# ScalarE ordering of the softmax exponentials, the sink exponential and the output-transpose evacuation in the NSA and SWA attention loops

A Trainium2 kernel in raw Bass, reviewed for correctness before it was run.

## The reference

~~~python
import numpy as np
import jax
import jax.numpy as jnp
from jax import lax
D_MODEL = 1024
BATCH = 1
SEQ = 512
DEPTH = 1
HEAD_DIM = 64
N_HEADS_NSA = 8
N_KV_NSA = 2
G_NSA = N_HEADS_NSA // N_KV_NSA
N_HEADS_SWA = 8
N_KV_SWA = 2
G_SWA = N_HEADS_SWA // N_KV_SWA
D_NSA = N_HEADS_NSA * HEAD_DIM
D_SWA = N_HEADS_SWA * HEAD_DIM
D_MIX = D_NSA + D_SWA
N_HEADS_TOTAL = N_HEADS_NSA + N_HEADS_SWA
KV_NSA = N_KV_NSA * HEAD_DIM
KV_SWA = N_KV_SWA * HEAD_DIM
N_NSA_BRANCHES = 3
IN_SPLITS = (D_NSA,) + (KV_NSA,) * (2 * N_NSA_BRANCHES) + (N_HEADS_NSA * N_NSA_BRANCHES, D_SWA, KV_SWA, KV_SWA)
N_IN = sum(IN_SPLITS)
CMP_LEN = 32
CMP_STRIDE = 16
CMP_HIDDEN = 256
SEL_LEN = 64
SEL_TOPK = 16
SEL_CHUNK = 64
NSA_WINDOW = 512
SWA_WINDOW = 128
BLOCK_Q = 128
N_EXPERTS = 16
N_GROUPS = 4
EXPERTS_PER_GROUP = N_EXPERTS // N_GROUPS
TOP_K = 2
D_EXPERT = 512
EPS = 1e-6
NEG_INF = -1e30
ATTN_SCALE = HEAD_DIM ** -0.5
kernel_name = 'hybrid_nsa_swa_sink_grouped_moe_adaln'
def rms_norm(x, gain):
    xf = x.astype(jnp.float32)
    y = xf * lax.rsqrt(jnp.mean(xf * xf, axis=-1, keepdims=True) + EPS)
    return (y * gain.astype(jnp.float32)).astype(x.dtype)
def alibi_slopes(first, count):
    h = jnp.arange(first + 1, first + count + 1, dtype=jnp.float32)
    return jnp.exp2(-8.0 * h / N_HEADS_TOTAL)
def banded_attention(q, k, v, slopes, window, sinks=None):
    B, T, Hkv, G, Dh = q.shape
    n_blk = T // BLOCK_Q
    span = window + BLOCK_Q
    kp = jnp.pad(k, ((0, 0), (window, 0), (0, 0), (0, 0)))
    vp = jnp.pad(v, ((0, 0), (window, 0), (0, 0), (0, 0)))
    q_b = q.reshape(B, n_blk, BLOCK_Q, Hkv, G, Dh).transpose(1, 0, 2, 3, 4, 5)
    dist = np.arange(BLOCK_Q)[:, None] + window - np.arange(span)[None, :]
    in_band = (dist >= 0) & (dist < window)
    dist_f = jnp.asarray(dist, jnp.float32)
    def one_block(args):
        i, qi = args
        ki = lax.dynamic_slice_in_dim(kp, i * BLOCK_Q, span, axis=1)
        vi = lax.dynamic_slice_in_dim(vp, i * BLOCK_Q, span, axis=1)
        s_abs = i * BLOCK_Q - window + jnp.arange(span)
        mask = in_band & (s_abs >= 0)[None, :]
        s = jnp.einsum('bqhgd,bkhd->bhgqk', qi, ki).astype(jnp.float32)
        s = s - slopes[:, :, None, None] * dist_f
        s = jnp.where(mask, s, NEG_INF)
        if sinks is None:
            p = jax.nn.softmax(s, axis=-1)
        else:
            sink = sinks.astype(jnp.float32)[:, :, None, None]
            m = jnp.maximum(jnp.max(s, axis=-1, keepdims=True), sink)
            e = jnp.exp(s - m)
            p = e / (jnp.sum(e, axis=-1, keepdims=True) + jnp.exp(sink - m))
        return jnp.einsum('bhgqk,bkhd->bqhgd', p.astype(vi.dtype), vi)
    o = lax.map(one_block, (jnp.arange(n_blk), q_b))
    return o.transpose(1, 0, 2, 3, 4, 5).reshape(B, T, Hkv, G, Dh)
def nsa_compressed(q, k, v, pos_k, pos_v, w1k, w2k, w1v, w2v, k_gain, slopes):
    B, T, Hkv, G, Dh = q.shape
    n_cmp = (T - CMP_LEN) // CMP_STRIDE + 1
    idx = np.arange(n_cmp)[:, None] * CMP_STRIDE + np.arange(CMP_LEN)[None, :]
    def compress(z, pos, w1, w2):
        blk = z[:, idx] + pos[None, None, :, None, :]
        blk = blk.transpose(0, 1, 3, 2, 4).reshape(B, n_cmp, Hkv, CMP_LEN * Dh)
        return jax.nn.gelu(blk @ w1) @ w2
    kc = rms_norm(compress(k, pos_k, w1k, w2k), k_gain)
    vc = compress(v, pos_v, w1v, w2v)
    dist = np.arange(T)[:, None] - idx[:, -1][None, :]
    valid = dist >= 0
    s = jnp.einsum('bthgd,bnhd->bthgn', q, kc).astype(jnp.float32)
    s = s - slopes[None, None, :, :, None] * jnp.asarray(dist, jnp.float32)[None, :, None, None, :]
    s = jnp.where(valid[None, :, None, None, :], s, NEG_INF)
    row_valid = jnp.asarray(valid.any(-1), jnp.float32)[None, :, None, None, None]
    p = jax.nn.softmax(s, axis=-1) * row_valid
    o = jnp.einsum('bthgn,bnhd->bthgd', p.astype(vc.dtype), vc)
    return o, p
def nsa_selected(q, k, v, p_cmp, slopes):
    B, T, Hkv, G, Dh = q.shape
    n_cmp = p_cmp.shape[-1]
    n_sel = T // SEL_LEN
    top = min(SEL_TOPK, n_sel)
    cs = np.arange(n_cmp) * CMP_STRIDE
    ss = np.arange(n_sel) * SEL_LEN
    overlap = np.clip(np.minimum(cs[:, None] + CMP_LEN, ss[None, :] + SEL_LEN)
                      - np.maximum(cs[:, None], ss[None, :]), 0, None) / CMP_LEN
    imp = jnp.einsum('bthgn,nj->bthj', p_cmp, jnp.asarray(overlap, jnp.float32))
    cur = np.arange(T) // SEL_LEN
    j = np.arange(n_sel)
    forced = (j[None, :] == 0) | (j[None, :] == cur[:, None]) | (j[None, :] == cur[:, None] - 1)
    future = j[None, :] > cur[:, None]
    imp = jnp.where(forced[None, :, None, :], 1e9, jnp.where(future[None, :, None, :], NEG_INF, imp))
    _, sel = lax.top_k(imp, top)
    k_blocks = k.reshape(B, n_sel, SEL_LEN, Hkv, Dh).transpose(0, 3, 1, 2, 4)
    v_blocks = v.reshape(B, n_sel, SEL_LEN, Hkv, Dh).transpose(0, 3, 1, 2, 4)
    n_chunk = T // SEL_CHUNK
    q_c = q.reshape(B, n_chunk, SEL_CHUNK, Hkv, G, Dh).transpose(1, 0, 3, 2, 4, 5)
    sel_c = sel.reshape(B, n_chunk, SEL_CHUNK, Hkv, top).transpose(1, 0, 3, 2, 4)
    b_ix = jnp.arange(B)[:, None, None, None]
    h_ix = jnp.arange(Hkv)[None, :, None, None]
    within = jnp.arange(SEL_LEN)
    def one_chunk(args):
        ci, qi, si = args
        kg = k_blocks[b_ix, h_ix, si]
        vg = v_blocks[b_ix, h_ix, si]
        t_q = ci * SEL_CHUNK + jnp.arange(SEL_CHUNK)
        s_pos = si[..., None] * SEL_LEN + within
        dist = (t_q[None, None, :, None, None] - s_pos).astype(jnp.float32)[:, :, :, None]
        s = jnp.einsum('bhcgd,bhcnkd->bhcgnk', qi, kg).astype(jnp.float32)
        s = s - slopes[None, :, None, :, None, None] * dist
        s = jnp.where(dist >= 0, s, NEG_INF).reshape(B, Hkv, SEL_CHUNK, G, top * SEL_LEN)
        p = jax.nn.softmax(s, axis=-1)
        vflat = vg.reshape(B, Hkv, SEL_CHUNK, top * SEL_LEN, Dh)
        return jnp.einsum('bhcgm,bhcmd->bhcgd', p.astype(vflat.dtype), vflat)
    o = lax.map(one_chunk, (jnp.arange(n_chunk), q_c, sel_c))
    return o.transpose(1, 0, 3, 2, 4, 5).reshape(B, T, Hkv, G, Dh)
def hybrid_mixer(u, w_in, w_out, q_gain_n, k_gain_n, pos_k, pos_v, w1k, w2k, w1v, w2v,
                 q_gain_s, k_gain_s, sinks, beta_n, beta_s):
    B, T, _ = u.shape
    parts = jnp.split(u @ w_in, np.cumsum(IN_SPLITS)[:-1].tolist(), axis=-1)
    q_n, k_c, v_c, k_sl, v_sl, k_w, v_w, gate_logits, q_s, k_s, v_s = parts
    def kv_n(z):
        return z.reshape(B, T, N_KV_NSA, HEAD_DIM)
    def kv_s(z):
        return z.reshape(B, T, N_KV_SWA, HEAD_DIM)
    slopes_swa = alibi_slopes(0, N_HEADS_SWA).reshape(N_KV_SWA, G_SWA)
    slopes_nsa = alibi_slopes(N_HEADS_SWA, N_HEADS_NSA).reshape(N_KV_NSA, G_NSA)
    q_n = rms_norm(q_n.reshape(B, T, N_KV_NSA, G_NSA, HEAD_DIM), q_gain_n) * ATTN_SCALE
    o_cmp, p_cmp = nsa_compressed(q_n, kv_n(k_c), kv_n(v_c), pos_k, pos_v, w1k, w2k, w1v, w2v,
                                  k_gain_n[0], slopes_nsa)
    o_slc = nsa_selected(q_n, rms_norm(kv_n(k_sl), k_gain_n[1]), kv_n(v_sl), p_cmp, slopes_nsa)
    o_win = banded_attention(q_n, rms_norm(kv_n(k_w), k_gain_n[2]), kv_n(v_w), slopes_nsa, NSA_WINDOW)
    g = jax.nn.sigmoid(gate_logits.reshape(B, T, N_KV_NSA, G_NSA, N_NSA_BRANCHES))
    o_nsa = (g[..., 0:1] * o_cmp + g[..., 1:2] * o_slc + g[..., 2:3] * o_win).reshape(B, T, D_NSA)
    q_s = rms_norm(q_s.reshape(B, T, N_KV_SWA, G_SWA, HEAD_DIM), q_gain_s) * ATTN_SCALE
    o_swa = banded_attention(q_s, rms_norm(kv_s(k_s), k_gain_s), kv_s(v_s), slopes_swa, SWA_WINDOW,
                             sinks.reshape(N_KV_SWA, G_SWA)).reshape(B, T, D_SWA)
    merged = jnp.concatenate([rms_norm(o_nsa, beta_n), rms_norm(o_swa, beta_s)], axis=-1)
    return merged @ w_out
def grouped_moe(u, w_router, w1, w3, w2):
    B, T, D = u.shape
    xt = u.reshape(B * T, D)
    aff = jax.nn.softmax((xt @ w_router).astype(jnp.float32), axis=-1)
    group_score = lax.top_k(aff.reshape(-1, N_GROUPS, EXPERTS_PER_GROUP), TOP_K)[0].sum(-1)
    g_sel = jnp.argmax(group_score, axis=-1)
    in_group = (jnp.arange(N_EXPERTS) // EXPERTS_PER_GROUP)[None, :] == g_sel[:, None]
    top_w, top_i = lax.top_k(jnp.where(in_group, aff, -1.0), TOP_K)
    top_w = top_w / jnp.sum(top_w, axis=-1, keepdims=True)
    gate = jnp.sum(jax.nn.one_hot(top_i, N_EXPERTS, dtype=jnp.float32) * top_w[..., None], axis=1)
    gate = gate.astype(xt.dtype)
    y = jnp.zeros_like(xt)
    for e in range(N_EXPERTS):
        h = jax.nn.silu(xt @ w1[e]) * (xt @ w3[e])
        y = y + gate[:, e:e + 1] * (h @ w2[e])
    return y.reshape(B, T, D)
def setup_inputs(seed: int = 0) -> dict:
    key = jax.random.key(seed)
    ks = jax.random.split(key, 28)
    L = DEPTH
    def nrm(k, shape, scale):
        return jax.random.normal(k, shape, jnp.float32) * scale
    def gain(k, shape):
        return 1.0 + 0.05 * jax.random.normal(k, shape, jnp.float32)
    return {
        'x': nrm(ks[0], (BATCH, SEQ, D_MODEL), 1.0),
        'c': nrm(ks[1], (BATCH, D_MODEL), 1.0),
        'w_router': nrm(ks[2], (D_MODEL, N_EXPERTS), D_MODEL ** -0.5),
        'ada_w': nrm(ks[3], (L, D_MODEL, 6 * D_MODEL), 0.5 * D_MODEL ** -0.5),
        'ada_b': nrm(ks[4], (L, 6 * D_MODEL), 0.01),
        'norm1_g': gain(ks[5], (L, D_MODEL)),
        'norm2_g': gain(ks[6], (L, D_MODEL)),
        'w_in': nrm(ks[7], (L, D_MODEL, N_IN), D_MODEL ** -0.5),
        'w_out': nrm(ks[8], (L, D_MIX, D_MODEL), D_MIX ** -0.5),
        'nsa_q_gain': gain(ks[9], (L, HEAD_DIM)),
        'nsa_k_gain': gain(ks[10], (L, N_NSA_BRANCHES, HEAD_DIM)),
        'cmp_pos_k': nrm(ks[11], (L, CMP_LEN, HEAD_DIM), 0.1),
        'cmp_pos_v': nrm(ks[12], (L, CMP_LEN, HEAD_DIM), 0.1),
        'cmp_w1_k': nrm(ks[13], (L, CMP_LEN * HEAD_DIM, CMP_HIDDEN), (CMP_LEN * HEAD_DIM) ** -0.5),
        'cmp_w2_k': nrm(ks[14], (L, CMP_HIDDEN, HEAD_DIM), CMP_HIDDEN ** -0.5),
        'cmp_w1_v': nrm(ks[15], (L, CMP_LEN * HEAD_DIM, CMP_HIDDEN), (CMP_LEN * HEAD_DIM) ** -0.5),
        'cmp_w2_v': nrm(ks[16], (L, CMP_HIDDEN, HEAD_DIM), CMP_HIDDEN ** -0.5),
        'swa_q_gain': gain(ks[17], (L, HEAD_DIM)),
        'swa_k_gain': gain(ks[18], (L, HEAD_DIM)),
        'swa_sinks': nrm(ks[19], (L, N_HEADS_SWA), 0.5),
        'beta_nsa': gain(ks[20], (L, D_NSA)),
        'beta_swa': gain(ks[21], (L, D_SWA)),
        'moe_w1': nrm(ks[22], (L, N_EXPERTS, D_MODEL, D_EXPERT), D_MODEL ** -0.5),
        'moe_w3': nrm(ks[23], (L, N_EXPERTS, D_MODEL, D_EXPERT), D_MODEL ** -0.5),
        'moe_w2': nrm(ks[24], (L, N_EXPERTS, D_EXPERT, D_MODEL), D_EXPERT ** -0.5),
    }
def reference(x, c, w_router, ada_w, ada_b, norm1_g, norm2_g, w_in, w_out, nsa_q_gain, nsa_k_gain,
              cmp_pos_k, cmp_pos_v, cmp_w1_k, cmp_w2_k, cmp_w1_v, cmp_w2_v, swa_q_gain, swa_k_gain,
              swa_sinks, beta_nsa, beta_swa, moe_w1, moe_w3, moe_w2):
    cond = jax.nn.silu(c)
    for l in range(DEPTH):
        mod = (cond @ ada_w[l] + ada_b[l])[:, None, :]
        sh1, sc1, g1, sh2, sc2, g2 = jnp.split(mod, 6, axis=-1)
        u = rms_norm(x, norm1_g[l]) * (1.0 + sc1) + sh1
        x = x + g1 * hybrid_mixer(u, w_in[l], w_out[l], nsa_q_gain[l], nsa_k_gain[l],
                                  cmp_pos_k[l], cmp_pos_v[l], cmp_w1_k[l], cmp_w2_k[l],
                                  cmp_w1_v[l], cmp_w2_v[l], swa_q_gain[l], swa_k_gain[l],
                                  swa_sinks[l], beta_nsa[l], beta_swa[l])
        u = rms_norm(x, norm2_g[l]) * (1.0 + sc2) + sh2
        x = x + g2 * grouped_moe(u, w_router, moe_w1[l], moe_w3[l], moe_w2[l])
    return x
_drawn_inputs = setup_inputs
def setup_inputs(seed=0):
    import zlib
    import numpy as np
    out = dict(_drawn_inputs(seed))
    spreads = {}
    factors = {'ada_b': 3.165,
     'nsa_q_gain': 4.93,
     'nsa_k_gain': 6.705,
     'cmp_pos_k': 5.502,
     'swa_q_gain': 7.367,
     'swa_k_gain': 3.879,
     'swa_sinks': 25.968,
     'beta_nsa': 3.974,
     'beta_swa': 3.806}
    for name, (base, spread) in spreads.items():
        noise = np.random.default_rng([zlib.crc32(name.encode()), seed]).standard_normal(out[name].shape)
        drawn = base * np.exp(spread * noise) if base else spread * noise
        out[name] = jnp.asarray(drawn.astype(out[name].dtype))
    for name, factor in factors.items():
        out[name] = (out[name] * factor).astype(out[name].dtype)
    return out
~~~

## The kernel before

This version passed the check below.

Parts that the change does not touch are left out, as marked.

~~~python
from contextlib import ExitStack
import concourse.bass as bass
from concourse import mybir
ALU = mybir.AluOpType
ACT = mybir.ActivationFunctionType
AX = mybir.AxisListType
F32 = mybir.dt.float32
BF16 = mybir.dt.bfloat16
I32 = mybir.dt.int32
U32 = mybir.dt.uint32
P = 128
T, D = 512, 1024
TT = T // P
KD = D // P
DH = 64
HN, HS, KV = 8, 8, 2
GQ = HN // KV
AUG = DH + 2
CMP_LEN, CMP_STRIDE, CMP_HID = 32, 16, 256
NC = (T - CMP_LEN) // CMP_STRIDE + 1
SWA_WINDOW = 128
NE, NG, EPG, DE = 16, 4, 4, 512
EPS = 1e-6
NEG = -1e30
C_QN, C_KC, C_VC, C_KSL, C_VSL, C_KW, C_VW, C_GATE, C_QS, C_KS, C_VS = (
    0, 512, 640, 768, 896, 1024, 1152, 1280, 1304, 1816, 1944)
N_IN = 2072
W_GROUPS = [(0, 512), (512, 512), (1024, 280), (1304, 512), (1816, 256)]
R_QN, R_QS, R_KSL, R_KW, R_KS, N_R = 0, 8, 16, 18, 20, 22
MAXB = (2 * T) // P + NE - 1
def decoder_layer(nc, x, c, w_router, ada_w, ada_b, norm1_g, norm2_g, w_in, w_out, nsa_q_gain, nsa_k_gain,
# ... lines 32 to 36 left out
    with ctx:
        def sb(name, shape, dt=F32):
            return ctx.enter_context(nc.sbuf_tensor(name, shape, dt))
        def sem(name):
            return ctx.enter_context(nc.semaphore(name))
# ... lines 42 to 57 left out
        pos_col = sb("pos_col", [P, CMP_LEN])
        sinks = sb("sinks", [P, HS])
        ident = sb("ident", [P, P])
        identb = sb("identb", [P, P], BF16)
# ... lines 62 to 86 left out
        qT = view(at, 2, T)
        probs = view(at, 4, T)
        probsT = view(at, 2, T)
        zT = probs.rearrange("p a b -> p (a b)")[:, 0:2 * T].rearrange("p (a b) -> p a b", a=2)
        kchat = view(at, KV, AUG)
        assert at[0] <= 6144
# ... lines 93 to 117 left out
        rowok = sb("rowok", [P, TT])
        nmax = sb("nmax", [P, 4, 2])
        sums = sb("sums", [P, 4, 2])
        fac = sb("fac", [P, 4, 2])
        esink = sb("esink", [P, 4, 2])
        kcss = sb("kcss", [P, 4])
        cmp_w1 = ring[:, 0, 0:CMP_LEN * CMP_HID].rearrange("p (l n) -> p l n", l=CMP_LEN)
# ... lines 125 to 142 left out
        S2 = [ctx.enter_context(nc.psum_tensor(f"score{i}", [P, 2, 512], F32)) for i in range(2)]
        banks = [S2[0][:, 0, :], S2[0][:, 1, :], S2[1][:, 0, :], S2[1][:, 1, :]]
        banks += [ctx.enter_context(nc.psum_tensor(f"bank{i}", [P, 512], F32))[:, :] for i in range(4, 8)]
# ... lines 146 to 170 left out
        n_ew = sem("n_ew")
        n_o = sem("n_o")
        w_w = sem("w_w")
        s_pj = sem("s_pj")
# ... lines 175 to 231 left out
        w_s = sem("w_s")
        w_m = sem("w_m")
        w_p = sem("w_p")
        w_es = sem("w_es")
        w_pt = sem("w_pt")
# ... lines 237 to 276 left out
        win_t = w_in[0].rearrange("(k p) n -> p k n", p=P)
        def REST(eng, body, last=GQ):
            with eng.Fori(1, last) as i:
                body(i, False)
        KSRC = [(C_KSL, R_KSL, 2), (C_KW, R_KW, 3), (C_KS, R_KS, 5)]
        V_COL = {0: C_VSL, 1: C_VW, 2: C_VS}
# ... lines 283 to 289 left out
        N_SMALL = 16 * (9 + 6)
        @block.sync
        def _(sp):
# ... lines 293 to 295 left out
            for b in range(2):
                half = slice(b * GQ * DH, (b + 1) * GQ * DH)
                sp.dma_start(vrow[24:28, b * DH:(b + 1) * DH], beta_nsa[0, half].rearrange("(i d) -> i d", d=DH)).then_inc(s_small, 16)
                sp.dma_start(vrow[28:32, b * DH:(b + 1) * DH], beta_swa[0, half].rearrange("(i d) -> i d", d=DH)).then_inc(s_small, 16)
# ... lines 300 to 320 left out
            sp.wait_ge(s_kcv, 1)
            for g in range(2):
                for b in range(2):
                    rows = w_out[0, g * 512 + b * 256:g * 512 + (b + 1) * 256, :]
                    sp.dma_start(w_out_sb[b * DH:(b + 1) * DH, 4 * g:4 * g + 4, :], rows.rearrange("(i d) n -> d i n", d=DH)).then_inc(s_wo, 16)
            def load_expert(e, b):
                for m, w in enumerate((moe_w1, moe_w3, moe_w2)):
                    sp.dma_start(exp_w[b][m], w[0, bass.ds(e, 1)].rearrange("a (k p) n -> p (a k) n", p=P)).then_inc(e_w[b], 16)
            sp.wait_ge(w_pv, 16)
            load_expert(0, 0)
            sp.wait_ge(o_pj, 2 * TT)
            load_expert(1, 1)
            with sp.Fori(1, NE // 2) as n:
                for b in range(2):
                    sp.wait_ge(e_py, n * 16 + (8 * b - 8))
                    load_expert(n * 2 + b, b)
            for i in range(2 * TT):
                sp.wait_ge(o_fin, i + 1)
                sp.dma_start(out_t[:, i // 2, (i % 2) * 512:(i % 2 + 1) * 512], y[:, i // 2, (i % 2) * 512:(i % 2 + 1) * 512]).then_inc(s_out, 16)
            sp.wait_ge(s_out, 16 * 2 * TT)
            if taps:
                sp.dma_start(taps['t_x2'].rearrange("(i p) n -> p i n", p=P), x_sb[:]).then_inc(s_out, 16)
                sp.dma_start(taps['t_aff'].rearrange("(i p) n -> p i n", p=P), aff).then_inc(s_out, 16)
                sp.wait_ge(s_out, 16 * 2 * TT + 32)
        @block.scalar
        def _(act):
            def step(ins):
                step.n += 1
                ins.then_inc(s_act, 1)
                act.wait_ge(s_act, step.n)
            step.n = 0
            gains = [nsa_q_gain[0:1], nsa_k_gain[0, 0:1], nsa_k_gain[0, 1:2], nsa_k_gain[0, 2:3], swa_q_gain[0:1], swa_k_gain[0:1]]
            for n, g in enumerate(gains):
                act.dma_start(gain_row[n:n + 1, 0:DH], g).then_inc(s_small, 16)
            act.dma_start(sinks[:], swa_sinks.broadcast_to([P, HS])).then_inc(s_sinks, 16)
            for g in range(2):
                act.wait_ge(s_acc0, g + 1)
                act.dma_start(acc[0:1, g, :], ada_b[0:1, g * 2048:(g + 1) * 2048]).then_inc(s_ada_b, 16)
            act.wait_ge(s_cols, 1)
            nc.scalar.activation(cond_e[:], vcol[:, 0:8], ACT.Exp, scale=-1.0).then_inc(s_ce, 1)
            act.wait_ge(s_x, 16)
            for i in range(TT):
                nc.scalar.activation(norm_x[:, i, :], x_sb[:, i, :], ACT.Square, accum_out=ssq[:, i:i + 1]).then_inc(s_ssq, 1)
            act.wait_ge(s_modc, 1)
            for k in range(1, KD, 2):
                act.wait_ge(s_tr, k + 1)
                nc.scalar.activation(featT[:, k, :], banks[k % 4][:], ACT.Identity, scale=mod_col[:, k:k + 1],
                                     bias=mod_col[:, 8 + k:9 + k]).then_inc(s_u_a, 1)
            for g, (c0, n) in enumerate(W_GROUPS):
                for i in range(1, TT, 2):
                    act.wait_ge(s_pj, g * TT + i + 1)
                    lo = 0
                    if g == 1:
                        lo = 2 * P
                        nc.scalar.activation(swap_kv(proj[:, i, C_KC:C_KC + lo], True), swap_kv(banks[4 + i][:, 0:lo], False), ACT.Copy)
                    nc.scalar.activation(proj[:, i, c0 + lo:c0 + n], banks[4 + i][:, lo:n], ACT.Copy).then_inc(s_pje_a, 1)
                act.wait_ge(s_pje_v, 2 * (g + 1))
                act.wait_ge(s_pje_a, 2 * (g + 1))
                at0, c1, w1 = [(0, C_QN, 512), (0, C_KSL, 128), (512, C_KW, 128), (2048, C_QS, 512), (1024, C_KS, 128)][g]
                if g == 1:
                    act.wait_ge(s_hred, 1)
                nc.scalar.activation(sqf[:, at0:at0 + TT * w1].rearrange("p (i n) -> p i n", i=TT), proj[:, :, c1:c1 + w1],
                                     ACT.Square).then_inc(s_sq, 1)
                if g + 3 < len(W_GROUPS):
                    act.wait_ge(s_pj, (g + 1) * TT)
                    c1, n1 = W_GROUPS[g + 3]
                    act.dma_start(w_stage[:, g % 3, :, 0:n1], win_t[:, :, c1:c1 + n1]).then_inc(s_win[g % 3], 16)
            nc.scalar.activation(gates[:], proj[:, :, C_GATE:C_GATE + 3 * HN], ACT.Exp, scale=-1.0).then_inc(s_gexp, 1)
            for n in range(6):
                act.wait_ge(s_kt, n + 1)
                nc.scalar.activation(kT[0:AUG, n, :], banks[n % 2][0:AUG, :], ACT.Copy,
                                     scale=gain_col[:, KSRC[n // 2][2]:KSRC[n // 2][2] + 1]).then_inc(s_kT, 1)
            for n in range(2):
                act.wait_ge(s_zt, n + 1)
                nc.scalar.activation(zT[:, n, :], banks[2 + n][:], ACT.Copy).then_inc(s_zT, 1)
            act.wait_ge(s_hid, 1)
            half = 2 * KV * NC
            for n in range(2):
                nc.scalar.activation(hidT[:, n * half:(n + 1) * half], banks[4 + n][:, 0:half], ACT.Gelu_apprx_tanh).then_inc(s_gelu, 1)
            act.wait_ge(s_kcc, 1)
            for v in range(KV):
                nc.scalar.activation(scr[0:NC, :], kc[0:NC, v, :], ACT.Square, accum_out=kcss[0:NC, v:v + 1]).then_inc(s_kcsq, 1)
                act.wait_ge(s_kcsq, v + 1)
            act.wait_ge(s_kct, 1)
            nc.scalar.activation(kcT[0:AUG, :, :], banks[6][0:AUG, 0:KV * NC].rearrange("p (a n) -> p a n", a=KV), ACT.Copy,
                                 scale=gain_col[:, 1:2]).then_inc(s_kcT, 1)
            def queries_T(i, b, qt, qT_sem, gain):
                act.wait_ge(qt, 2 * i + b + 1)
                nc.scalar.activation(qT[0:AUG, b, :], banks[7][0:AUG, :], ACT.Copy, scale=gain_col[:, gain:gain + 1]).then_inc(qT_sem, 1)
            def out_T(i, chunk, beta, sem):
                nc.scalar.activation(squares[:, bass.ds(i + chunk, 1), :].rearrange("p a n -> p (a n)"), banks[6][:], ACT.Square)
                nc.scalar.activation(featT[:, bass.ds(i + chunk, 1), :].rearrange("p a n -> p (a n)"), banks[6][:], ACT.Copy,
                                     scale=vcol[:, bass.ds(i + beta, 1)]).then_inc(sem, 1)
            def pT_out(g, q, fresh):
                w = P * (q + 1)
                act.wait_ge(n_pt, g + 1)
                if not fresh:
                    act.wait_ge(n_pv, g)
                nc.scalar.activation(probsT[:, 1, 0:w], banks[5][:, 0:w], ACT.Copy).then_inc(n_pT_a, 1)
            def nsa(i, first):
                queries_T(i, 0, n_qt, n_qT, 0)
                queries_T(i, 1, n_qt, n_qT, 0)
                for u in range(8):
                    b, q = u % 2, u // 2
                    w = P * (q + 1)
                    if u == 2:
                        act.wait_ge(n_scx, i + 1)
                        nc.scalar.activation(ecm[:], scm[:], ACT.Exp).then_inc(n_ec, 1)
                    if u == 3 and not first:
                        act.wait_ge(n_pv, 8 * i)
                        out_T(i - 1, 0, 24, n_o)
                    act.wait_ge(n_m, 8 * i + u + 1)
                    if not (first and u < 2):
                        act.wait_ge(n_pt, 8 * i + u - 1)
                    for r in range(2):
                        ins = nc.scalar.activation(probs[:, 2 * b + r, 0:w], S2[b][:, r, 0:w], ACT.Exp,
                                                   bias=nmax[:, b, r:r + 1], accum_out=sums[:, b, r:r + 1])
                    ins.then_inc(n_p, 1)
                    if not (first and u < 2):
                        pT_out(8 * i + u - 2, (u - 2) % 8 // 2, first and u == 2)
                    if u in (5, 6):
                        act.wait_ge(n_pct, 2 * i + u - 4)
                        nc.scalar.activation(pcT[0:NC, :], banks[7][0:NC, :], ACT.Copy).then_inc(n_pcT, 1)
            nsa(0, True)
            REST(act, nsa)
            for g in (30, 31):
                pT_out(g, 3, False)
            act.wait_ge(n_pv, 32)
            out_T(3, 0, 24, n_o)
            def swa_evac(g, fresh):
                act.wait_ge(w_pt, g + 1)
                if not fresh:
                    act.wait_ge(w_pv, g - 1)
                nc.scalar.activation(probsT[:, 1, :], banks[5][:], ACT.Copy).then_inc(w_pT_a, 1)
            def swa(i, first):
                queries_T(i, 0, w_qt, w_qT, 4)
                queries_T(i, 1, w_qt, w_qT, 4)
                for u in range(4):
                    if u == 3 and not first:
                        act.wait_ge(w_pv, 4 * i)
                        out_T(i - 1, 4, 28, w_o)
                    act.wait_ge(w_m, 4 * i + u + 1)
                    nc.scalar.activation(esink[:, u, :], nmax[:, u, 0:2], ACT.Exp, bias=sinks[:, bass.ds(i + GQ * (u % 2), 1)])
                    for q in range(2):
                        ins = nc.scalar.activation(probs[:, u, q * 2 * P:(q + 1) * 2 * P], banks[u][:, q * 2 * P:(q + 1) * 2 * P],
                                                   ACT.Exp, bias=nmax[:, u, q:q + 1], accum_out=sums[:, u, q:q + 1])
                    ins.then_inc(w_p, 1)
                    if u == 3 or (u == 1 and not first):
                        swa_evac(4 * i + u - 2, first)
            swa(0, True)
            REST(act, swa)
            swa_evac(15, False)
            act.wait_ge(w_pv, 16)
            out_T(3, 4, 28, w_o)
            act.wait_ge(o_rs, 1)
            def scaled(j):
                act.wait_ge(o_pj, j + 1)
                if j >= 2:
                    act.wait_ge(o_x, j - 1)
                nc.scalar.activation(o_tmp[:, j % 2, :], banks[2 * (j % 2)], ACT.Copy, scale=orstd[:, j // 2:j // 2 + 1]).then_inc(o_a, 1)
            def squares2(i):
                act.wait_ge(o_x, 2 * i + 2)
                nc.scalar.activation(junk2, x_sb[:, i, :], ACT.Square, accum_out=ssq2[:, i:i + 1]).then_inc(r_sq, 1)
                act.wait_ge(r_sq, i + 1)
            def u2_out(i):
                act.wait_ge(r_tr, i + 1)
                for k in range(4):
                    m = nc.scalar.activation(featT[:, 4 + k, i * P:(i + 1) * P], banks[5 + 2 * (i % 2)][:, k * P:(k + 1) * P],
                                             ACT.Identity, scale=mod_col[:, 20 + k:21 + k], bias=mod_col[:, 28 + k:29 + k])
                m.then_inc(r_ev_a, 1)
            for j in range(2 * TT):
                scaled(j)
                if j % 2 == 1 and j >= 3:
                    squares2((j - 3) // 2)
                if j % 2 == 1 and j >= 5:
                    u2_out((j - 5) // 2)
            squares2(3)
            u2_out(2)
            u2_out(3)
            act.wait_ge(r_lm, 1)
            nc.scalar.activation(aff, aff, ACT.Exp).then_inc(r_ex, 1)
            def hidden(e, f, first):
                act.wait_ge(e_pj, e * 4 + (f + 1))
                if not (first and f < 2):
                    act.wait_ge(e_h, e * 4 + (f - 1))
                nc.scalar.activation(silu[:, f % 2, :], banks[2 * (f % 2)], ACT.Silu).then_inc(e_si, 1)
            for b in range(2):
                for f in range(4):
                    hidden(b, f, b == 0)
            with act.Fori(1, NE // 2) as n:
                for b in range(2):
                    for f in range(4):
                        hidden(n * 2 + b, f, False)
        @block.gpsimd
        def _(pool):
            nc.gpsimd.memset(ident[:], 0.0).then_inc(s_gp, 1)
            nc.gpsimd.memset(acc[:, 0, :], 0.0).then_inc(s_acc0, 1)
            nc.gpsimd.memset(acc[:, 1, :], 0.0).then_inc(s_acc0, 1)
            nc.gpsimd.memset(ones[:], 1.0).then_inc(s_gp, 1)
            nc.gpsimd.memset(gain_row[:, DH:AUG], 1.0).then_inc(s_const, 1)
            nc.gpsimd.memset(minus_half[:], -0.5).then_inc(s_gp, 1)
            pool.wait_ge(s_gp, 3)
            nc.gpsimd.affine_select(out=ident[:], in_=ident[:], compare_op=ALU.not_equal, fill=1.0, base=0,
                                    pattern=[[-1, P]], channel_multiplier=1).then_inc(s_const, 1)
            pool.wait_ge(s_const, 2)
            nc.gpsimd.tensor_copy(identb[:], ident[:]).then_inc(s_const, 1)
            nc.gpsimd.memset(causal[:], 0.0)
            nc.gpsimd.memset(before[:], 0.0)
            nc.gpsimd.memset(allmask[:], NEG)
            nc.gpsimd.memset(cmpmask[:], 0.0)
            nc.gpsimd.memset(rowok[:], 1.0)
            nc.gpsimd.memset(zeros_b[:], 0.0)
            nc.gpsimd.iota(tpos_i[:], pattern=[[P, TT]], base=0, channel_multiplier=1)
            nc.gpsimd.iota(cpos_i[:], pattern=[[0, 1]], base=CMP_LEN - 1, channel_multiplier=CMP_STRIDE).then_inc(s_poolc, 1)
            pool.wait_ge(s_poolc, 1)
            nc.gpsimd.affine_select(out=causal[:], in_=causal[:], compare_op=ALU.is_ge, fill=NEG, base=0,
                                    pattern=[[-1, P]], channel_multiplier=1)
            nc.gpsimd.affine_select(out=before[:], in_=before[:], compare_op=ALU.is_gt, fill=NEG, base=0,
                                    pattern=[[1, P]], channel_multiplier=-1)
            nc.gpsimd.affine_select(out=cmpmask[:], in_=cmpmask[:], compare_op=ALU.is_ge, fill=NEG, base=1 - CMP_LEN,
                                    pattern=[[P, TT], [-CMP_STRIDE, NC]], channel_multiplier=1)
            nc.gpsimd.affine_select(out=rowok[:], in_=rowok[:], compare_op=ALU.is_ge, fill=0.0, base=1 - CMP_LEN,
                                    pattern=[[P, TT]], channel_multiplier=1)
            nc.gpsimd.tensor_copy(tpos[:], tpos_i[:])
            nc.gpsimd.tensor_copy(cpos[:], cpos_i[:]).then_inc(s_poolc, 1)
            pool.wait_ge(s_poolc, 2)
            for h in range(HN + HS):
                slope = (slopes_nsa + slopes_swa)[h]
                nc.gpsimd.memset(augq[:, h, :, 0], slope)
                ins = nc.gpsimd.tensor_scalar(augq[:, h, :, 1], tpos[:], -slope, None, ALU.mult)
            ins.then_inc(s_mask, 1)
            pool.wait_ge(s_ms, 1)
            nc.gpsimd.tensor_tensor(rstd[:], rstd[:], minus_half[:, 0:TT], ALU.pow).then_inc(s_rs, 1)
            pool.wait_ge(s_mod, 1)
            nc.gpsimd.memset(acc[:, 0, :], 0.0).then_inc(s_acc0, 1)
            pool.wait_ge(s_acc0, 3)
            pool.dma_start(acc[0:1, 0, :], ada_b[0:1, 4096:6144]).then_inc(s_ada_b2, 16)
            pool.wait_ge(s_mod, 2)
            nc.gpsimd.memset(pcT[:, :], 0.0)
            nc.gpsimd.memset(vc[:, :, :], 0.0).then_inc(s_pad, 1)
            pool.wait_ge(s_hms, 1)
            nc.gpsimd.tensor_tensor(hrstd[:].rearrange("p i r -> p (i r)"), hrstd[:].rearrange("p i r -> p (i r)"),
                                    minus_half[:], ALU.pow).then_inc(s_hrs, 1)
            pool.wait_ge(s_kcms, 1)
            nc.gpsimd.tensor_tensor(kcss[0:NC, 0:2], kcss[0:NC, 0:2], minus_half[0:NC, 0:2], ALU.pow).then_inc(s_kcrs, 1)
            for k in range(EPG):
                ins = nc.gpsimd.memset(descend[:, k:k + 1], float(EPG - k))
            ins.then_inc(s_desc, 1)
            pool.wait_ge(o_ms, 1)
            nc.gpsimd.tensor_tensor(orstd, orstd, minus_half[:, 0:2 * TT], ALU.pow).then_inc(o_rs, 1)
            for i in range(TT):
                pool.wait_ge(r_ms, i + 1)
                nc.gpsimd.tensor_tensor(rstd2[:, i:i + 1], rstd2[:, i:i + 1], minus_half[:, 0:1], ALU.pow).then_inc(r_rs, 1)
        @block.vector
        def _(dve):
            def step(ins):
                step.n += 1
                ins.then_inc(s_dve, 1)
                dve.wait_ge(s_dve, step.n)
            step.n = 0
# ... lines 581 to 619 left out
            for g, (c0, w) in enumerate(W_GROUPS):
                for i in range(0, TT, 2):
# ... lines 622 to 626 left out
                    nc.vector.tensor_copy(proj[:, i, c0 + lo:c0 + w], banks[4 + i][:, lo:w]).then_inc(s_pje_v, 1)
                    if i == 0 and g > 0:
                        dve.wait_ge(s_sq, g)
                        at0, r0, nh = [(0, R_QN, 8), (0, R_KSL, 2), (512, R_KW, 2), (2048, R_QS, 8)][g - 1]
# ... lines 631 to 651 left out
            for b in range(2):
                nc.vector.tensor_copy(khat[:, b, :, DH], tpos[:])
                ins = nc.vector.memset(khat[:, b, :, DH + 1], 1.0)
            nc.vector.tensor_copy(kchat[0:NC, :, DH], cpos[0:NC, 0:1].broadcast_to([NC, KV]))
            nc.vector.memset(kchat[0:NC, :, DH + 1], 1.0)
# ... lines 657 to 670 left out
            for v in range(KV):
                win = zT[:, v, 0:NC * CMP_STRIDE].rearrange("p (n l) -> p l n", l=CMP_STRIDE)
                win2 = zT[:, v, CMP_STRIDE:CMP_STRIDE + NC * CMP_STRIDE].rearrange("p (n l) -> p l n", l=CMP_STRIDE)
                for half, w in ((0, win), (1, win2)):
                    lo = half * CMP_STRIDE
                    ins = nc.vector.tensor_tensor(blk[:, lo:lo + CMP_STRIDE, v * NC:(v + 1) * NC], w,
                                                  pos_col[:, lo:lo + CMP_STRIDE].unsqueeze(2).broadcast_to([P, CMP_STRIDE, NC]), ALU.add)
            ins.then_inc(s_blk, 1)
            dve.wait_ge(s_kcv, 1)
            b5 = banks[7][0:NC, 0:4 * DH].rearrange("p (a n) -> p a n", a=4)
# ... lines 681 to 687 left out
            for v in range(KV):
                ins = nc.vector.tensor_scalar(kchat[0:NC, v, 0:DH], kc[0:NC, v, :], kcss[0:NC, v:v + 1], None, ALU.mult)
            ins.then_inc(s_kchat, 1)
            def queries(i, b, c0, r0, h0, qhat_sem):
                q = proj[:, :, bass.ds(i * DH + (c0 + b * GQ * DH), DH)]
                nc.vector.scalar_tensor_tensor(out=qhat[:, b, :, 0:DH], in0=q, scalar=DH ** -0.5,
                                               in1=hrstd[:, :, bass.ds(i + (r0 + b * GQ), 1)].broadcast_to([P, TT, DH]),
                                               op0=ALU.mult, op1=ALU.mult)
                nc.vector.tensor_copy(qhat[:, b, :, DH:AUG], augq[:, bass.ds(i + (h0 + b * GQ), 1), :, :].rearrange(
                    "p a i c -> p (a i) c")).then_inc(qhat_sem, 1)
            def chain(ins, sem, base):
                chain.n += 1
                ins.then_inc(sem, 1)
                dve.wait_ge(sem, base + chain.n)
            def gate_cols(i, b, lo, n):
                return gates[:, :, bass.ds(i * 3 + (3 * GQ * b + lo), n)]
            def weigh(i, u, base):
                b, q = u % 2, u // 2
                w = P * (q + 1)
                dve.wait_ge(n_p, 8 * i + u + 1)
                chain(nc.vector.reciprocal(fac[:, b, 0:2], sums[:, b, 0:2]), n_chain, base)
                chain(nc.vector.tensor_tensor(fac[:, b, 0:2], fac[:, b, 0:2], gate_cols(i, b, 1, 2)[:, q, :], ALU.mult), n_chain, base)
                for r in range(2):
                    ins = nc.vector.tensor_scalar(probs[:, 2 * b + r, 0:w], probs[:, 2 * b + r, 0:w], fac[:, b, r:r + 1], None, ALU.mult)
                ins.then_inc(n_w, 1)
            def pT_out(g, q, fresh):
                w = P * (q + 1)
                dve.wait_ge(n_pt, g + 1)
                if not fresh:
                    dve.wait_ge(n_pv, g)
                nc.vector.tensor_copy(probsT[:, 0, 0:w], banks[4][:, 0:w]).then_inc(n_pT_v, 1)
            PER_NSA, PER_SWA = 22, 12
            def nsa(i, first):
                chain.n = 0
                base = PER_NSA * i
                for u in range(8):
# ... lines 724 to 734 left out
                    dve.wait_ge(n_s, 8 * i + u + 1)
                    nc.vector.tensor_reduce(nmax[:, b, 0:2], S2[b][:, :, 0:w], AX.X, ALU.max, negate=True).then_inc(n_m, 1)
                    if u > 0:
                        weigh(i, u - 1, base)
                    if not (first and u < 2):
                        pT_out(8 * i + u - 2, (u - 2) % 8 // 2, first and u == 2)
                    if u == 4:
                        dve.wait_ge(n_ec, i + 1)
                        chain(nc.vector.tensor_reduce(cfac[:], ecm[:], AX.X, ALU.add), n_chain, base)
                        chain(nc.vector.reciprocal(cfac[:], cfac[:]), n_chain, base)
                        for c2 in range(2):
                            ins = nc.vector.tensor_tensor(cfac[:, c2, :], cfac[:, c2, :], gate_cols(i, c2, 0, 1).rearrange(
                                "p i a -> p (i a)"), ALU.mult)
                        chain(ins, n_chain, base)
                        nc.vector.tensor_tensor(ecm[:].rearrange("p b i n -> p (b i) n"), ecm[:].rearrange("p b i n -> p (b i) n"),
                                                cfac[:].rearrange("p b i -> p (b i)").unsqueeze(2).broadcast_to([P, 2 * TT, NC]),
# ... lines 751 to 761 left out
            nsa_then_queries(0, True)
            REST(dve, nsa_then_queries, GQ - 1)
            nsa(GQ - 1, False)
            for b in range(2):
                queries(0, b, C_QS, R_QS, HN, w_qhat)
            for g in (30, 31):
                pT_out(g, 3, False)
            def swa_weigh(i, u, base):
                dve.wait_ge(w_p, 4 * i + u + 1)
                chain(nc.vector.tensor_tensor(fac[:, u, 0:2], sums[:, u, 0:2], esink[:, u, :], ALU.add), w_chain, base)
                chain(nc.vector.reciprocal(fac[:, u, 0:2], fac[:, u, 0:2]), w_chain, base)
                for q in range(2):
                    ins = nc.vector.tensor_scalar(probs[:, u, q * 2 * P:(q + 1) * 2 * P], probs[:, u, q * 2 * P:(q + 1) * 2 * P],
                                                  fac[:, u, q:q + 1], None, ALU.mult)
                ins.then_inc(w_w, 1)
            def swa_evac(g, u, fresh):
                dve.wait_ge(w_pt, g + 1)
                if not fresh:
                    dve.wait_ge(w_pv, g - 1)
                lo = P if u < 2 else 0
                nc.vector.tensor_copy(probsT[:, 0, lo:512], banks[4][:, lo:512]).then_inc(w_pT_v, 1)
            def swa(i, first):
                chain.n = 0
                base = PER_SWA * i
                for u in range(4):
                    b = u % 2
                    dve.wait_ge(w_s, 4 * i + u + 1)
                    chain(nc.vector.tensor_reduce(nmax[:, u, 0:2], banks[u][:].rearrange("p (q n) -> p q n", q=2), AX.X, ALU.max),
                          w_chain, base)
                    nc.vector.tensor_scalar(nmax[:, u, 0:2], nmax[:, u, 0:2], sinks[:, bass.ds(i + GQ * b, 1)], -1.0,
                                            ALU.max, ALU.mult).then_inc(w_m, 1)
                    if u > 0:
                        swa_weigh(i, u - 1, base)
                    if u == 2 or (u == 0 and not first):
                        swa_evac(4 * i + u - 2, (u - 2) % 4, first)
                swa_weigh(i, 3, base)
# ... lines 798 to 803 left out
            swa_then_queries(0, True)
            REST(dve, swa_then_queries, GQ - 1)
            swa(GQ - 1, False)
            swa_evac(14, 2, False)
            dve.wait_ge(n_o, GQ)
            dve.wait_ge(w_o, GQ)
            for n in range(1, 4):
                nc.vector.tensor_tensor(squares[:, 4, :], squares[:, 4, :], squares[:, 4 + n, :], ALU.add).then_inc(o_sq, 1)
# ... lines 812 to 838 left out
            for j in range(2 * TT):
                residual1(j)
                if j % 2 == 1 and j >= 3:
                    norm2((j - 3) // 2)
                if j % 2 == 1 and j >= 5:
                    u2_out((j - 5) // 2)
            norm2(3)
            u2_out(2)
            u2_out(3)
            def ch(ins):
                chain(ins, r_chain, 0)
            def g4(v):
                return v.rearrange("p i (g e) -> p (i g) e", e=EPG)
# ... lines 852 to 884 left out
            def expert(e, first):
                for f in range(4):
                    dve.wait_ge(e_si, e * 4 + (f + 1))
                    if f == 0 and not first:
                        dve.wait_ge(e_py, e * 8)
                    nc.vector.tensor_tensor(hT[:, f, :], silu[:, f % 2, :], banks[2 * (f % 2) + 1], ALU.mult).then_inc(e_h, 1)
                for j in range(8):
                    i, h = j // 2, slice((j % 2) * 512, (j % 2 + 1) * 512)
                    dve.wait_ge(e_py, e * 8 + (j + 1))
                    b = banks[4 + j % 4]
                    g = gate[:, i, bass.ds(e, 1)]
                    if first:
                        nc.vector.tensor_scalar(y[:, i, h], b, g, None, ALU.mult).then_inc(e_ya, 1)
# ... lines 898 to 912 left out
        def _(pe):
# ... lines 914 to 1008 left out
            def clear_out(o_sem, i, first):
                if not first:
                    pe.wait_ge(o_sem, i)
                for b in range(2):
                    nc.tensor.matmul(banks[6][b * DH:(b + 1) * DH, :], zeros_b[:, 0:DH], zeros_b[:], start=True, stop=False,
                                     skip_group_check=True)
            def nsa_T(g, q, b, fresh):
                pe.wait_ge(n_w, g + 1)
                if not fresh:
                    pe.wait_ge(n_pT_v, g)
                    pe.wait_ge(n_pT_a, g)
                for r in range(2):
                    for k in range(q + 1):
                        m = nc.tensor.transpose(banks[4 + r][:, k * P:(k + 1) * P], probs[:, 2 * b + r, k * P:(k + 1) * P], ident[:])
                m.then_inc(n_pt, 1)
            def nsa_PV(g, q, b):
# ... lines 1025 to 1032 left out
            def nsa(i, first):
                queries_T(i, 0, n_qhat, n_qT, n_qt)
                queries_T(i, 1, n_qhat, n_qT, n_qt)
                for u in range(8):
                    b, q = u % 2, u // 2
                    w = P * (q + 1)
                    if u < 2:
                        pe.wait_ge(n_qT, 2 * i + b + 1)
                    if not (first and u < 2):
                        pe.wait_ge(n_p, 8 * i + u - 1)
                    for r in range(2):
# ... lines 1044 to 1053 left out
                    if u == 3:
                        clear_out(n_o, i, first)
                    if not (first and u < 3):
                        nsa_PV(8 * i + u - 3, (u - 3) % 8 // 2, (u - 3) % 2)
                    if not (first and u < 2):
                        nsa_T(8 * i + u - 2, (u - 2) % 8 // 2, b, first and u == 2)
                    if u >= 6:
                        pe.wait_ge(n_pcT, 2 * i + u - 5)
# ... lines 1062 to 1075 left out
            def swa_T(i, u, first):
                v = (u - 2) % 4
                pe.wait_ge(w_w, 4 * i + u - 1)
                if not first:
                    pe.wait_ge(w_pT_v if v % 2 == 0 else w_pT_a, 2 * i + (u - 2) // 2)
                for k in range(1 if v < 2 else 0, 4):
                    m = nc.tensor.transpose(banks[4 + v % 2][:, k * P:(k + 1) * P], probs[:, v, k * P:(k + 1) * P], ident[:])
                m.then_inc(w_pt, 1)
            def swa_PV(i, u):
# ... lines 1085 to 1094 left out
            def swa(i, first):
                queries_T(i, 0, w_qhat, w_qT, w_qt)
                queries_T(i, 1, w_qhat, w_qT, w_qt)
                for u in range(4):
                    b, p = u % 2, u // 2
                    if u < 2:
                        pe.wait_ge(w_qT, 2 * i + b + 1)
                    if not first:
                        pe.wait_ge(w_p, 4 * i + u - 3)
                    S = banks[u]
                    for q in (2 * p, 2 * p + 1):
# ... lines 1106 to 1115 left out
                    if u == 3:
                        if first:
                            pe.wait_ge(n_o, GQ)
                        clear_out(w_o, i, first)
                    if u == 3 or not first:
                        swa_PV(i, u)
                    if u >= 2 or not first:
                        swa_T(i, u, first)
            pe.wait_ge(n_p, 8 * GQ)
            swa(0, True)
            REST(pe, swa)
# ... lines 1127 to 1131 left out
            pe.wait_ge(o_sq, 6)
            pe.wait_ge(w_qT, 2 * GQ)
            for g in range(2):
                for i in range(TT):
# ... lines 1136 to 1138 left out
            pe.wait_ge(s_wo, 64)
            pe.wait_ge(w_p, 16)
            pe.wait_ge(n_o, GQ)
            pe.wait_ge(w_o, GQ)
            def out_project(j):
                i, h = j // 2, slice((j % 2) * 512, (j % 2 + 1) * 512)
# ... lines 1145 to 1168 left out
            for j in range(2 * TT):
                out_project(j)
                if j % 2 == 1 and j >= 5:
                    x_hat_T((j - 5) // 2)
            pe.wait_ge(s_wr, 16)
# ... lines 1174 to 1180 left out
            def expert(e, b, n, first):
                pe.wait_ge(e_w[b], 48 if n is None else n * 48 + 48)
                w1, w3, w2 = exp_w[b]
                for f in range(4):
                    if not (first and f < 2):
                        pe.wait_ge(e_h, e * 4 + (f - 1))
                    elif f == 0:
# ... lines 1188 to 1193 left out
                for j in range(8):
                    i, h = j // 2, slice((j % 2) * 512, (j % 2 + 1) * 512)
                    if j == 0:
                        pe.wait_ge(e_h, e * 4 + 4)
                    if not (first and j < 4):
                        pe.wait_ge(e_ya, e * 8 + (j - 3))
                    for f in range(4):
# ... lines 1201 to 1207 left out
_INS = ['x', 'c', 'w_router', 'ada_w', 'ada_b', 'norm1_g', 'norm2_g', 'w_in', 'w_out', 'nsa_q_gain', 'nsa_k_gain',
        'cmp_pos_k', 'cmp_pos_v', 'cmp_w1_k', 'cmp_w2_k', 'cmp_w1_v', 'cmp_w2_v', 'swa_q_gain', 'swa_k_gain',
        'swa_sinks', 'beta_nsa', 'beta_swa', 'moe_w1', 'moe_w3', 'moe_w2']
def kernel(**inputs):
# ... lines 1212 to 1217 left out
    for name in _INS:
        a = _np.ascontiguousarray(inputs[name])
        arrays[f"in_{name}"] = a
        args.append(nc.dram_tensor(f"in_{name}", a.shape, _mybir.dt.from_np(a.dtype), kind="ExternalInput").ap())
    args.append(nc.dram_tensor("out_dram", (1, T, D), F32, kind="ExternalOutput").ap())
# ... lines 1223 to 1226 left out
~~~

## The change

The change puts the score exponentials, which feed VectorE and the PE, ahead of the less urgent evacuation of the previous head's output. In both loops `out_T` for head `i - 1` now runs after the exponentials of unit 3. In the sliding-window loop the sink exponential also follows the two score exponentials and carries the `w_p` increment. The arithmetic and the number of increments are meant to stay the same.

~~~diff
--- before.py
+++ after.py
@@ -427,16 +427,17 @@
                         act.wait_ge(n_scx, i + 1)
                         nc.scalar.activation(ecm[:], scm[:], ACT.Exp).then_inc(n_ec, 1)
                     if u == 3 and not first:
                         act.wait_ge(n_pv, 8 * i)
-                        out_T(i - 1, 0, 24, n_o)
                     act.wait_ge(n_m, 8 * i + u + 1)
                     if not (first and u < 2):
                         act.wait_ge(n_pt, 8 * i + u - 1)
                     for r in range(2):
                         ins = nc.scalar.activation(probs[:, 2 * b + r, 0:w], S2[b][:, r, 0:w], ACT.Exp,
                                                    bias=nmax[:, b, r:r + 1], accum_out=sums[:, b, r:r + 1])
                     ins.then_inc(n_p, 1)
+                    if u == 3 and not first:
+                        out_T(i - 1, 0, 24, n_o)
                     if not (first and u < 2):
                         pT_out(8 * i + u - 2, (u - 2) % 8 // 2, first and u == 2)
                     if u in (5, 6):
                         act.wait_ge(n_pct, 2 * i + u - 4)
@@ -457,15 +458,16 @@
                 queries_T(i, 1, w_qt, w_qT, 4)
                 for u in range(4):
                     if u == 3 and not first:
                         act.wait_ge(w_pv, 4 * i)
+                    act.wait_ge(w_m, 4 * i + u + 1)
+                    for q in range(2):
+                        nc.scalar.activation(probs[:, u, q * 2 * P:(q + 1) * 2 * P], banks[u][:, q * 2 * P:(q + 1) * 2 * P],
+                                                   ACT.Exp, bias=nmax[:, u, q:q + 1], accum_out=sums[:, u, q:q + 1])
+                    nc.scalar.activation(esink[:, u, :], nmax[:, u, 0:2], ACT.Exp,
+                                         bias=sinks[:, bass.ds(i + GQ * (u % 2), 1)]).then_inc(w_p, 1)
+                    if u == 3 and not first:
                         out_T(i - 1, 4, 28, w_o)
-                    act.wait_ge(w_m, 4 * i + u + 1)
-                    nc.scalar.activation(esink[:, u, :], nmax[:, u, 0:2], ACT.Exp, bias=sinks[:, bass.ds(i + GQ * (u % 2), 1)])
-                    for q in range(2):
-                        ins = nc.scalar.activation(probs[:, u, q * 2 * P:(q + 1) * 2 * P], banks[u][:, q * 2 * P:(q + 1) * 2 * P],
-                                                   ACT.Exp, bias=nmax[:, u, q:q + 1], accum_out=sums[:, u, q:q + 1])
-                    ins.then_inc(w_p, 1)
                     if u == 3 or (u == 1 and not first):
                         swa_evac(4 * i + u - 2, first)
             swa(0, True)
             REST(act, swa)
~~~

## The check

The check is the build for the chip, then a run in the instruction-level simulator with its race detector on. The run must end, and the outputs must be finite and agree with the reference within bounds. The ways it can end:

A. it passes
B. a data race: two accesses to the same memory (SBUF, PSUM or DRAM) that nothing orders, a PSUM bank conflict among them
C. a semaphore race: a wait that different increments can meet, or an increment or clear that is not ordered with a wait and can change what the wait sees
D. deadlock or hang: instructions wait on each other for ever, whether the build finds the cycle, the simulator stops, or the run times out
E. NaN or inf turns up in an output or on the way
F. wrong values: finite, but they differ from the reference by more than the check allows
G. a read of memory that was never written or still holds another tile's data, or an access out of bounds
H. the build refuses the kernel: no space, an operand or instruction that the hardware rules do not allow, or a check of the builder such as low-precision accumulation
I. the chip stops the program with an error

## The review, before the run

The riskiest point is the new position of `out_T(i - 1, 0, 24, n_o)` in the NSA loop. It is the only visible producer of `n_o`, and the PE waits on `n_o` in the middle of its own unit 3.

**NSA, ScalarE at u == 3, i >= 1.** The order is now:
- `act.wait_ge(n_pv, 8 * i)`
- `act.wait_ge(n_m, 8 * i + u + 1)`
- `act.wait_ge(n_pt, 8 * i + u - 1)`
- two Exp activations with `n_p`
- `out_T`, which increments `n_o`

The `n_pt` wait protects `probs[:, 2 * b + r, ...]`. Unit 3 reuses the slots of unit 1, so group 8i+1 must have been transposed first, which means `n_pt` at 8i+2.

**NSA, PE at u == 3, i >= 1.** The order is:
- scores
- `clear_out(n_o, i, first)`, which does `pe.wait_ge(o_sem, i)`
- `nsa_PV(8 * i + u - 3, ...)`
- `nsa_T(8 * i + u - 2, ...)`

The last of these transposes group 8i+1 and makes the increment that brings `n_pt` to 8i+2. `nsa_T` increments `n_pt` once per call, through `m.then_inc(n_pt, 1)` after both loops.

**Numbers for i = 1.**
- The PE finishes unit 2 having transposed groups 0 to 8, so `n_pt` is 9. Its PV of group 7 brings `n_pv` to 8.
- ScalarE enters unit 3. `n_pv >= 8` is met. `n_m >= 12` can be met once the PE issues the unit 3 scores. It then waits for `n_pt >= 10`.
- The PE reaches `clear_out` and waits for `n_o >= 1`. `n_o` is still 0, because trip 0 skips `out_T` and trip 1's call now lies behind the `n_pt` wait.
- The tenth `n_pt` increment belongs to `nsa_T(9, ...)`, which is behind `clear_out` in the PE's program order.
- VectorE does the unit 3 maximum and `weigh(1, 2)`, since `n_p` is 11. It then stops in `pT_out(9, ...)`, which also needs `n_pt >= 10`.

ScalarE waits for the PE and the PE waits for ScalarE. Before the change, `out_T` needed only `n_pv >= 8`, which unit 2's PV supplies, so `n_o` rose before ScalarE looked at `n_pt`. The hidden score lines do not rescue this: wherever `n_s` is incremented, `nsa_T` stays after `clear_out`.

**NSA trip 0.** `clear_out` skips its wait and `out_T` is not called, so trip 0 runs as before. The stop comes in the first `Fori` trip, before the SWA code is reached.

**SWA `out_T`.** The exponential at u == 3 waits on `w_pv` 4i and `w_m` 4i+4 but has no wait on `w_pt`. The maximum needs the unit 3 scores, which appear to precede `clear_out(w_o, ...)`. `probs[:, u, :]` has four slots, and the earlier `swa_evac` calls on ScalarE wait for the transposes: `swa_evac(4i-1)` at u == 1 covers units 2 and 3. This move looks safe alone.

**SWA `w_p` on the sink exponential.** There is still one increment per unit. The earlier version relied on a preceding ScalarE activation being complete when a later one signalled. The new version relies on the same thing for `sums`, `probs` and the read of `banks[u]`. `esink` and `sums` are both done before `swa_weigh` passes `w_p`. No value changes.

**PSUM bank 6.** `out_T` reads `banks[6]` after `n_pv` 8i or `w_pv` 4i. The PE rewrites it only after `n_o` or `w_o`. The guard is correct as exclusion; the trouble is its place in the order.

**Shapes, dtypes, numerics.** Operands, slices and scales are unchanged, so there is no new build restriction, uninitialised read or out-of-bounds access.

The place that deserves the least trust is `act.wait_ge(n_pt, 8 * i + u - 1)` at u == 3, now ahead of the `out_T` that releases `clear_out`.

Chances: A 3%, B 1%, C 1%, D 94%, E 0%, F 1%, G 0%, H 0%, I 0%.

Forecast: D.

## The result

The version deadlocked.

~~~text
DeadlockException: Deadlock detected!
simulate(): machine quiescent with 18 timeline(s) still parked — deadlock:
  core 0 I-1213: parked on SemWait { wait: SyncWait { sync_type: semaphore, id: 180, ant_name: Some("n_pt"), wait_mode: sem_ge_reg, wait_value: None, wait_reg: Some("DVE_tmp_1123") }, receive_overhead_ns: 11 }
  core 0 I-122: parked on SemWait { wait: SyncWait { sync_type: semaphore, id: 197, ant_name: Some("w_pv"), wait_mode: sem_ge_imm, wait_value: Some(16), wait_reg: None }, receive_overhead_ns: 0 }
  core 0 I-2957: parked on DeviceAcquire { device: Engine { engine: PE, component: WAIT_STAGE }, role: OTHER, parts: DeviceParts { mask: 65535, mode: 0 } }
  core 0 I-2957: parked on SemWait { wait: SyncWait { sync_type: semaphore, id: 130, ant_name: Some("n_o"), wait_mode: sem_ge_reg, wait_value: None, wait_reg: Some("PE_PE_REST_fori_2839_i_snap_2842") }, receive_overhead_ns: 29 }
  core 0 I-2958: parked on DeviceAcquire { device: Engine { engine: PE, component: WAIT_STAGE }, role: OTHER, parts: DeviceParts { mask: 65535, mode: 0 } }
  core 0 I-2960: parked on DeviceAcquire { device: Engine { engine: PE, component: WAIT_STAGE }, role: OTHER, parts: DeviceParts { mask: 65535, mode: 0 } }
  core 0 I-389: parked on DeviceAcquire { device: Engine { engine: Activation, component: WAIT_STAGE }, role: OTHER, parts: DeviceParts { mask: 65535, mode: 0 } }
  core 0 I-389: parked on SemWait { wait: SyncWait { sync_type: semaphore, id: 180, ant_name: Some("n_pt"), wait_mode: sem_ge_reg, wait_value: None, wait_reg: Some("Activation_tmp_362") }, receive_overhead_ns: 8 }
  core 0 I-390: parked on DeviceAcquire { device: Engine { engine: Activation, component: WAIT_STAGE }, role: OTHER, parts: DeviceParts { mask: 65535, mode: 0 } }
  core 0 I-3981: parked on DeviceAcquire { device: Engine { engine: Pool, component: WAIT_STAGE }, role: OTHER, parts: DeviceParts { mask: 65535, mode: 0 } }
  core 0 I-4000: parked on DeviceAcquire { device: Engine { engine: Activation, component: WAIT_STAGE }, role: OTHER, parts: DeviceParts { mask: 65535, mode: 0 } }
  core 0 I-793: parked on SemWait { wait: SyncWait { sync_type: semaphore, id: 206, ant_name: Some("o_ms"), wait_mode: sem_ge_imm, wait_value: Some(1), wait_reg: None }, receive_overhead_ns: 35 }
  core 0 I-795: parked on DeviceAcquire { device: Engine { engine: Pool, component: WAIT_STAGE }, role: OTHER, parts: DeviceParts { mask: 65535, mode: 0 } }
  core 0 I-797: parked on DeviceAcquire { device: Engine { engine: Pool, component: WAIT_STAGE }, role: OTHER, parts: DeviceParts { mask: 65535, mode: 0 } }
[cut]
~~~

## The repair

A later version passed the same check. Against the failing version:

~~~diff
--- before.py
+++ after.py
@@ -420,28 +420,28 @@
             def nsa(i, first):
                 queries_T(i, 0, n_qt, n_qT, 0)
                 queries_T(i, 1, n_qt, n_qT, 0)
                 for u in range(8):
                     b, q = u % 2, u // 2
                     w = P * (q + 1)
                     if u == 2:
                         act.wait_ge(n_scx, i + 1)
                         nc.scalar.activation(ecm[:], scm[:], ACT.Exp).then_inc(n_ec, 1)
-                    if u == 3 and not first:
+                    if u == 2 and not first:
                         act.wait_ge(n_pv, 8 * i)
                     act.wait_ge(n_m, 8 * i + u + 1)
                     if not (first and u < 2):
                         act.wait_ge(n_pt, 8 * i + u - 1)
                     for r in range(2):
                         ins = nc.scalar.activation(probs[:, 2 * b + r, 0:w], S2[b][:, r, 0:w], ACT.Exp,
                                                    bias=nmax[:, b, r:r + 1], accum_out=sums[:, b, r:r + 1])
                     ins.then_inc(n_p, 1)
-                    if u == 3 and not first:
+                    if u == 2 and not first:
                         out_T(i - 1, 0, 24, n_o)
                     if not (first and u < 2):
                         pT_out(8 * i + u - 2, (u - 2) % 8 // 2, first and u == 2)
                     if u in (5, 6):
                         act.wait_ge(n_pct, 2 * i + u - 4)
                         nc.scalar.activation(pcT[0:NC, :], banks[7][0:NC, :], ACT.Copy).then_inc(n_pcT, 1)
             nsa(0, True)
             REST(act, nsa)
             for g in (30, 31):
~~~

## Which parts matter

Each of these was run through the same check:

- only the part of the repair at lines 429 to 429 (from `if u == 3 and not first:`) of the failing version: deadlocked, as before
- only the part of the repair at lines 438 to 438 (from `if u == 3 and not first:`) of the failing version: passed the check

## Why

**Cause.** In the NSA loop, the change moved ScalarE's `out_T(i - 1, 0, 24, n_o)` behind `act.wait_ge(n_pt, 8 * i + u - 1)`. On the PE, the transpose that satisfies that wait lies behind `clear_out(n_o, i, first)`. `clear_out` waits for the `n_o` increment that `out_T` makes.

**Program order at u == 3, i = 1** (the first `Fori` trip):

- ScalarE: wait `n_pv >= 8`, wait `n_m >= 12`, wait `n_pt >= 10`, two Exp activations with `n_p`, then `out_T` raising `n_o` to 1.
- PE: `clear_out`, which waits `n_o >= 1`; then `nsa_PV(8, ...)`; then `nsa_T(9, ...)`.

**Count.** `nsa_T` increments `n_pt` once per call, so group g brings it to g + 1.

- Trip 0 calls it at u = 2 to 7, for groups 0 to 5.
- Trip 1 calls it at u = 0, 1 and 2, for groups 6, 7 and 8.

So `n_pt` is 9 when the PE reaches `clear_out`, and ScalarE needs 10. The tenth increment is behind the PE's wait for `n_o`, and the first `n_o` increment is behind ScalarE's wait for `n_pt`. Neither engine can move.

Trip 0 escapes because `clear_out` skips its wait when `first` is true. In the version that passed, `out_T` stood before the `n_pt` wait, so `n_o` rose first.

**The message.** It shows the PE parked on `n_o` with the register of the PE's REST loop, and ScalarE (I-389) parked on `n_pt`. A wait on `n_pt` with a VectorE register is also parked, which fits `pT_out(9, ...)` and its need for `n_pt >= 10`. The waits on `w_pv` 16 and `o_ms` 1 belong to later phases and are consequences. The register values are not printed. Trip 1 follows from the count, since that is the first trip with this wait.

**What removes it.** The runs of parts decide.

- Changing only line 438, the condition on `out_T`, to `u == 2` passes.
- Changing only line 429, the condition on the `n_pv` wait, deadlocks as before, because `out_T` still sits behind the u == 3 `n_pt` wait.

With `out_T` at u == 2, the `n_pt` wait ahead of it asks for 8i + 1. That is group 8i, transposed by the PE's own unit 2, before `clear_out`. `n_o` therefore rises without anything from the PE's unit 3. This is a cure: the cycle is gone while `clear_out` keeps its guard on bank 6.

**Is bank 6 still safe with line 438 alone?** In that version the explicit `n_pv` wait comes only at u == 3, after `out_T`. The order still holds. At unit 2 the PE issues `nsa_PV(8i - 1, ...)` before `nsa_T(8i, ...)`, and ScalarE has waited for that transpose's increment. The Trainium skill page "TensorE: Matmul & The Clock Gate" says matmuls start and complete in program order, and the race detector accepted this version. Line 429's change restates the dependency openly but is not needed for the pass.

**Unrelated.** The SWA edits, which move `out_T` after the exponentials and put `w_p` on the sink exponential, are untouched by the repair and stand in the version that passed.

**Not settled.** The runs say nothing about the speed of either placement. The bodies of `nsa_PV` and the score lines are left out, but neither can put `nsa_T(9, ...)` ahead of `clear_out`.

## On a chip

The kernel would hang on a chip too: ScalarE's queue is strict FIFO and the PE's matmuls, transposes among them, start in program order, so no timing lets either the PE or ScalarE pass. This rests on the code's order and counts; the Trainium skill page "Debugging Trainium Hangs" names an unsatisfiable set of semaphore waits as a cause of kernel hangs. No chip run is shown.

## The review in hindsight

The review was right, in letter and in mechanism. The deciding step was setting the two engines' unit 3 side by side and counting: "`n_pt` is 9", while ScalarE "waits for `n_pt >= 10`", and "The tenth `n_pt` increment belongs to `nsa_T(9, ...)`, which is behind `clear_out`". The tool's parked waits on `n_o` and `n_pt` match this, and the VectorE wait on `n_pt` fits the review's prediction that VectorE stops in `pT_out(9, ...)`. Its judgement that the SWA moves were safe is borne out: the repair left them as they were and passed.

One statement is loose. It calls `out_T(i - 1, 0, 24, n_o)` "the only visible producer of `n_o`", but `out_T(3, 0, 24, n_o)` after the loop also increments it. The conclusion is unaffected, because ScalarE reaches that call only after leaving the loop in which it is stuck.

## What to carry to other kernels

When an instruction that signals a semaphore is moved later on its engine, list every wait it now sits behind, and find where on the other engine each of those waits is satisfied. If that place comes after the other engine's wait for the moved signal, the two engines stop. Count it with real numbers for the first trip in which the waits are active, since a `first` branch can let trip 0 pass. Moving the signal to an earlier unit removes the cycle only if its remaining waits are met before the other engine's wait, as they are in the version with line 438 alone, which passed. The order of the data that the moved instruction reads must then be checked again.
